# A change to a kernel

A Trainium2 kernel in raw Bass. Each change is traced through the code before it is run; then its result is given, and at the end why.

## The inputs

From the reference program:

~~~python
D_MODEL = 1024
BATCH = 1
SEQ = 512
DEPTH = 1
DEC_BATCH = 1
DEC_SEQ = 1024
PAST_LEN = 128
D_RNN = 1280
N_LRU_BLOCKS = 8
LRU_BLOCK = D_RNN // N_LRU_BLOCKS
LRU_C = 8.0
LRU_CONV_W = 4
LRU_CONV_PAD = (2, 1)
HEAD_DIM = 128
N_HEADS = D_MODEL // HEAD_DIM
N_KV_HEADS = 2
GROUP = N_HEADS // N_KV_HEADS
WINDOW = 128
BLOCK = 128
N_BUCKETS = 32
MAX_DISTANCE = 128
Q_DIM = N_HEADS * HEAD_DIM
KV_DIM = N_KV_HEADS * HEAD_DIM
D_FF = 3 * D_MODEL
FFN_CONV_W = 3
FFN_CONV_PAD = (1, 1)
ALPHA = (2.0 * DEPTH) ** 0.25
BETA = (8.0 * DEPTH) ** -0.25
LN_EPS = 1e-5
NEG_INF = -1e30
SPLIT_SIZES = (D_RNN, D_RNN, Q_DIM, KV_DIM, KV_DIM, D_MODEL, D_MODEL)
SPLIT_IDX = tuple(sum(SPLIT_SIZES[:i + 1]) for i in range(len(SPLIT_SIZES) - 1))
D_IN = sum(SPLIT_SIZES)
V_OFF = 2 * D_RNN + Q_DIM + KV_DIM
kernel_name = "hybrid_rglru_swa_encoder"
~~~

The reference program's inputs, by name, type and shape:

~~~text
x_prompt: float32 [1, 512, 1024]
x_sample: float32 [1, 1024, 1024]
rel_table: float32 [32, 8]
w_in: float32 [1, 1024, 6144]
b_in: float32 [1, 6144]
w_lru_conv: float32 [1, 4, 1280]
b_lru_conv: float32 [1, 1280]
w_rg_a: float32 [1, 2, 8, 160, 160]
b_rg_a: float32 [1, 2, 8, 160]
w_rg_x: float32 [1, 2, 8, 160, 160]
b_rg_x: float32 [1, 2, 8, 160]
lru_lambda: float32 [1, 2, 1280]
w_lru_out: float32 [1, 1280, 1024]
attn_sink: float32 [1, 8]
w_attn_out: float32 [1, 1024, 1024]
w_o: float32 [1, 1024, 1024]
b_o: float32 [1, 1024]
ln1_g: float32 [1, 1024]
ln1_b: float32 [1, 1024]
w_up: float32 [1, 1024, 6144]
b_up: float32 [1, 6144]
w_ffn_conv: float32 [1, 3, 6144]
b_ffn_conv: float32 [1, 6144]
w_down: float32 [1, 3072, 1024]
b_down: float32 [1, 1024]
ln2_g: float32 [1, 1024]
ln2_b: float32 [1, 1024]
~~~

## The kernel

This version passes the check below. Parts that the changes do not touch are left out, as marked.

~~~python
import math
from contextlib import ExitStack, contextmanager
import numpy as np
import concourse.bass as bass
from concourse import mybir
F32 = mybir.dt.float32
F32R = mybir.dt.float32r
ALU = mybir.AluOpType
ACT = mybir.ActivationFunctionType
P = 128
D_MODEL = 1024
KD = D_MODEL // P
D_RNN = 1280
BLOCKS = 8
BLOCK_CH = D_RNN // BLOCKS
REST = BLOCK_CH - P
HALF = P // REST
RT = BLOCKS + BLOCKS // HALF
# ... lines 19 to 36 left out
TMAX = max(SEQS)
COLS = {}
_at = 0
for _name, _n in (("b_u", RT), ("b_g", RT), ("conv_b", RT), ("conv_w", 4 * RT), ("lam", 2 * RT),
                  ("b_gate", 4 * BLOCKS), ("b_gate_rest", BLOCKS), ("b_qkv", 12), ("b_mix", 16),
# ... lines 42 to 93 left out
def build(nc, A, out):
    ctx = ExitStack()
    with ctx:
# ... lines 97 to 123 left out
        lam_t = [small[:, 160 + 2 * RT * i:160 + 2 * RT * (i + 1)] for i in range(4)]
# ... lines 125 to 128 left out
        narrow_yr = [place(f"YR{n}1", [P, RT - BLOCKS, SEQS[1]], F32R) for n in "HL"]
# ... lines 130 to 144 left out
        gelu_g = place("gelu_g", [P, TMAX])
# ... lines 146 to 149 left out
        gelu_gr = place("gelu_gr", [P, TMAX])
        sigr = [place(f"sigr{i}", [P, TMAX]) for i in range(4)]
# ... lines 152 to 173 left out
        YR = [[place(f"YR{n}", [P, RT - BLOCKS, TMAX], F32R) for n in "HL"], narrow_yr]
# ... lines 175 to 225 left out
        gs_dram = scratch("gs_dram", (BLOCKS, 96, GATEW))
# ... lines 227 to 254 left out
        slab_done = sem("slab_done")
        cols_in = sem("cols_in")
        consts_in = sem("consts_in")
        consts_ready = sem("consts_ready")
# ... lines 259 to 262 left out
        exp_lam = sem("exp_lam")
# ... lines 264 to 266 left out
        x_landed = [sem(f"x_landed{i}") for i in range(KD // 2)]
# ... lines 268 to 281 left out
        q_ready = of_each("q_ready")
# ... lines 283 to 354 left out
                    assert self.count - before == per, (self.count - before, per)
                self.turns = 0
                self.count = before + n * per
        def end_phase(eng, number, wait=True):
            eng.drain().then_inc(phase_end, 1)
            if wait:
                eng.wait_ge(phase_end, 3 * number)
        def chunks(T):
            return range(T // CH)
        def is_short(T):
            return 2 * T <= TMAX
        def side(buf, jj, T):
            at = (jj % 2) * T if is_short(T) else 0
            return buf[:, at:at + T]
        def side_user(h, jj, T):
            back = 2 if is_short(T) else 1
            k = HALF * h + jj - back
            return None if k < 0 else 5 * (k // HALF) + k % HALF
        REST_TILE = HALF
        order_lru = [("u", 0, REST_TILE), ("u", 0, 0), ("u", 0, 1),
# ... lines 375 to 381 stand in the diff
                     ("gates", 1, 3), ("g", 1, 3)]
        slab_at = {e: i for i, e in enumerate(order_lru)}
        proj_at = {e: i for i, e in enumerate([e for e in order_lru if e[0] != "gates"])}
        channel_at = {e[1:]: i for i, e in enumerate([e for e in order_lru if e[0] == "u"])}
        def feature_tile(h, jj):
            return BLOCKS + h if jj == REST_TILE else HALF * h + jj
        def behind_gates(h, jj):
            at = slab_at[("gates", h, jj)] + 1
            out = []
            while at < len(order_lru) and order_lru[at][0] != "gates":
                out.append(order_lru[at])
                at += 1
            return out
        phases = ["lru", "attn", "mlp"]
        def out_before(q):
            return sum(T // P // 2 for T in SEQS[:q])
        def end_of(q, phase):
            return q * len(phases) + phases.index(phase) + 1
        def gate_banks(T):
            return 4 if is_short(T) else 2
        def gate_bank(i, T):
            return 4 + i % 4 if is_short(T) else 4 + 2 * (i % 2)
        def stack_rests(eng, q, T, h, jj):
            eng.wait_ge(u_split[q], channel_at[(h, REST_TILE)] + 1)
# ... lines 406 to 408 left out
        def move_rest_gates(eng, q, T, h, jj):
            eng.wait_ge(gate_evac[q], 5 * (HALF * h + jj + 1) + gate_banks(T))
            for m in range(4):
                eng.dma_start(sigr[m][REST * jj:REST * (jj + 1), 0:T],
# ... lines 413 to 417 left out
        def store_y(eng, q, T, h, jj):
            tile, number = feature_tile(h, jj), 5 * h + jj
            eng.wait_ge(y_ready[q], number + 2)
            eng.dma_start(yh_dram[q][tile, :, :], tau[number % 2][1][:, 0:T]).then_inc(y_stored[q], 16)
            eng.dma_start(yl_dram[q][tile, :, :], tau[number % 2][0][:, 0:T]).then_inc(y_stored[q], 16)
        with nc.Block() as block:
            @block.sync
            def _(sp):
                def load(s, slot, src, width=D_MODEL):
                    sp.wait_ge(split_done, s + 1)
                    sp.dma_start(raw[slot][:, 0:width], src).then_inc(raw_in[slot], 16)
                def save(s, slot, width=D_MODEL):
                    sp.wait_ge(split_done, s + 3)
                    sp.dma_start(w_split[s, :, :, 0:width], slabs[0][slot][:, :, 0:width].bitcast(F32)).then_inc(
                        w_saved[slot] if slot < 5 else wo_saved, 16)
                def fetch(free, s, slot, width=D_MODEL):
                    sp.wait_ge(slab_done, free)
                    sp.dma_start(slabs[1][slot][:, :, 0:width].bitcast(F32), w_split[s, :, :, 0:width]).then_inc(w_landed[slot], 16)
                def moves_of_block(q, T, h, jj):
                    if jj == 0:
# ... lines 438 to 460 stand in the diff
                def two_at_a_time(phase, array, width, width_ahead, between=lambda: None):
                    s0 = first_slab(0, phase)
                    for k in range(2):
                        load(s0 + k, k, array[k, :, :], width)
                        save(s0 + k - 2, k, width_ahead)
                        if phase == "attn" and order_lru[s0 + k - 2][0] == "gates":
                            sp.dma_start(gs_dram[blk, :, :], gs[:, :].bitcast(F32)).then_inc(gs_saved, 16)
                    between()
                    with sp.Fori(0, SLABS[phase] // 2 - 1) as i:
                        for k in range(2):
                            load(s0 + 2 * i + k + 2, k, array[2 * i + k + 2, :, :], width)
                            save(s0 + 2 * i + k, k, width)
                def load_y(q, T):
                    sp.wait_ge(y_stored[q], 32 * (RT + 1))
                    sp.wait_ge(slab_done, first_slab(q, "y_lru") + 2)
                    for i in range(BLOCKS // 2):
                        for dst, src in zip(X[q], (yh_dram, yl_dram)):
                            for k in (2 * i, 2 * i + 1):
                                sp.dma_start(dst[:, k, 0:T].bitcast(F32), src[q][k, :, :]).then_inc(y_in[i][q], 16)
                    if q:
                        for dst, src in zip(YR[q], (yh_dram, yl_dram)):
                            sp.dma_start(dst[:, :, 0:T].bitcast(F32), src[q][BLOCKS:RT, :, :].rearrange("k p t -> p k t")).then_inc(y_in[4][q], 16)
# ... lines 483 to 493 left out
                with sp.Fori(0, NG - 1) as i:
# ... lines 495 to 499 left out
                for slot in range(5):
                    sp.wait_ge(w_saved[slot], 16 * TOTAL[0][slot])
                sp.wait_ge(wo_saved, 16 * 6)
                sp.wait_ge(gs_saved, 16 * BLOCKS)
                T = SEQS[1]
                mlp_end = first_slab(0, "mlp") + 12 * (NG - 1) + 3
                last_gates = None
                for n, (kind, h, jj) in enumerate(order_lru):
                    s = first_slab(1, "lru") + n
                    if n < 4:
                        if n == 3:
                            sp.wait_ge(x_split, 2 * KD)
                        free = mlp_end + (7, 8, 11, 11)[n]
                    else:
                        free = s - 4 + 3
                    fetch(free, n, slot_of(1, "lru", n), width_of[n])
                    if kind == "gates":
                        blk = HALF * h + jj
                        if blk:
                            sp.wait_ge(slab_done, last_gates + 3)
                        last_gates = s
# ... lines 521 to 526 stand in the diff
                    for n in range(SLABS[phase]):
                        free = first_slab(1, phase) + n - 4 + 3
                        if (phase, n) == ("y_lru", 3):
                            load_y(1, T)
                        fetch(free, FIRST[phase] + n, slot_of(1, phase, n), width)
                        if (phase, n) in WITH:
                            k = WITH.index((phase, n))
                            sp.wait_ge(phase_end, 3 * end_of(1, "attn"))
                            fetch(free, FIRST["w_o"] + k, slot_of(1, "w_o", k))
                fetch(first_slab(1, "mlp") - SLABS["w_o"] - 4 + 3, FIRST["w_o"] + 6, slot_of(1, "w_o", 6))
                fetch(first_slab(1, "w_o") + 2, FIRST["w_o"] + 7, slot_of(1, "w_o", 7))
                s0 = first_slab(1, "mlp")
                for n in range(12):
                    if n == 1:
                        sp.wait_ge(res_taken[1], T // P - 2)
                    if n == 2:
                        sp.wait_ge(res_taken[1], T // P)
                    first_use = SLOT[n] not in SLOT[:n]
                    fetch(s0 + (2 if first_use and n > 2 else 3 - SLABS["w_o"] if first_use else n - slot_user(n) + 3),
                          FIRST["mlp"] + n, SLOT[n])
                with sp.Fori(0, NG - 1) as i:
# ... lines 548 to 550 left out
            def _(pool):
                order = Order(pool, pool_step)
                pool.sem_inc(split_done, 2)
                def split(s, slot, landed, width, saves):
                    pool.wait_ge(raw_in[slot], landed)
                    pool.wait_ge(slab_done, s + 1)
# ... lines 557 to 571 left out
                if True:
                    q, T = 0, SEQS[0]
                    s0 = first_slab(q, "lru")
                    gate = 0
                    for n, (kind, h, jj) in enumerate(order_lru):
                        ins = split(s0 + n, n % 2, 16 * ((s0 + n) // 2 + 1), GATEW if kind == "gates" else D_MODEL,
                                    use(0, "lru", n) - 1)
                        if kind == "gates":
                            order(ins)
                            gate += 1
                            ins = split_stack(16 * (BLOCKS * q + gate))
# ... lines 583 to 592 left out
                    for k in range(KD):
                        pool.wait_ge(raw_in[k % 2], landed(s0, k // 2, 0))
                        if k < 2:
                            pool.wait_ge(slab_done, first_slab(q, "y_lru") + SLABS["y_lru"] + 2)
                        elif k < 6:
                            pool.wait_ge(slab_done, s0 + 2)
# ... lines 599 to 605 left out
                    def split_mlp(s, n, landed, free, saves):
                        slot = SLOT[n]
                        pool.wait_ge(raw_in[n % 2], landed)
                        pool.wait_ge(slab_done, free)
# ... lines 610 to 641 left out
            def _(pe):
                pe.sem_inc(slab_done, 2)
# ... lines 644 to 664 left out
                def project(group, T, phase, n, nk=KD, rhs=x_rhs, ready=None, g=0):
                    slab_in(q, phase, n, g)
                    product(group, T, nk, slab_lhs(slot_of(q, phase, n)), rhs, ready).then_inc(slab_done, 1)
                for q, T in enumerate(SEQS):
                    s0 = first_slab(q, "lru")
                    def proj(e, ready=None):
                        p, n = proj_at[e], slab_at[e]
                        pe.wait_ge(proj_evac[q], p + 1)
                        project(p % 2, T, "lru", n, ready=ready)
                    def gates(h, jj):
                        n = slab_at[("gates", h, jj)]
                        blk = HALF * h + jj
                        slab_in(q, "lru", n)
                        if q:
                            pe.wait_ge(stack_in, 16 * (BLOCKS + blk + 1))
# ... lines 680 to 683 left out
                        for m in range(5):
# ... lines 685 to 695 left out
                            last.then_inc(gate_full[q] if m < 4 else slab_done, 1)
                    for e in order_lru[AHEAD if q else 0:]:
                        if e[0] == "gates":
                            gates(e[1], e[2])
# ... lines 700 to 719 left out
                    for kv in range(KV):
# ... lines 721 to 761 left out
                        def mixture_gates(n, side):
                            if n * per_block >= FILLS[kv]:
                                return
                            f = n * per_block + (side if per_block == 2 else 0)
                            c = 0 if per_block == 2 else side
                            slab = FILL_AT[kv] + f
                            if side == 0:
                                pe.wait_ge(mix_taken[q], MIX_AT[kv] + n * per_block)
                            slab_in(q, "attn", slab)
                            for k in range(KD):
                                for i, (wl, xl) in enumerate(((0, 0), (0, 1), (1, 0))):
                                    last = nc.tensor.matmul(ps[:, 2 + side, :],
# ... lines 774 to 776 left out
                            if per_block == 2 or side == 1:
                                last.then_inc(slab_done, 1)
# ... lines 779 to 820 left out
                    def y_rhs(t, kk, c):
                        if kk < BLOCKS:
                            return x_rhs(t, kk, c)
                        return YR[q][t][:, kk - BLOCKS, c * CH:(c + 1) * CH]
                    def y_ready_of(kk):
                        if kk % 2 == 0:
                            pe.wait_ge(y_in[kk // 2][q], 64 if kk < BLOCKS else 32)
                    def y_product(m, part):
                        return product(m % 2, T, RT, slab_lhs(slot_of(q, "y_lru", m)), y_rhs, y_ready_of, part)
                    for m in range(2):
                        slab_in(q, "y_lru", m)
                        y_product(m, range(BLOCKS))
                    for m in range(2):
                        y_product(m, range(BLOCKS, RT)).then_inc(slab_done, 1)
                    for m in range(2, KD):
                        pe.wait_ge(prod_taken[q], m + 1)
                        slab_in(q, "y_lru", m)
                        y_product(m, range(RT)).then_inc(slab_done, 1)
# ... lines 839 to 855 left out
                    def turn_back(side, k):
                        g = side * KD + k
                        if k >= 2:
                            pe.wait_ge(x1_made[q], g - 1)
                        for t in range(nt // 2):
                            last = nc.tensor.transpose(ps[:, 4 + 2 * side + k % 2, t * P:(t + 1) * P],
                                                       acc[:, side * nt // 2 + t, k * P:(k + 1) * P], ident[:, :])
# ... lines 863 to 872 left out
                    for tt in range(nt // 2, nt):
# ... lines 874 to 878 left out
                        for k in range(KD):
                            last = mixed_out(tt, k)
                            if tt == nt - 1:
                                last.then_inc(slab_done, 1)
# ... lines 883 to 895 left out
                    def up_half(n, side):
                        at = side * TH
                        dst = ps[:, 2 * n + at // CH, at % CH:at % CH + TH]
                        slab_in(q, "mlp", n)
                        turns = BACK_AT[1] if n == 1 and side == 0 else ()
                        for k in range(KD):
# ... lines 902 to 905 left out
                            pe.wait_ge(x1_split[q], KD * side + k + 1)
# ... lines 907 to 921 left out
                    def down(g, first):
                        for kk in range(FG):
                            for tt in range(first):
# ... lines 925 to 930 left out
                                if tt == nt - 1:
                                    last.then_inc(slab_done, 1)
                                elif kk == FG - 1:
                                    last.then_inc(down_full[q], 1)
                        for tt in range(first, nt):
# ... lines 936 to 939 left out
                            for kk in range(FG):
                                last = down_part(g, tt, kk)
                                if tt == nt - 1:
                                    last.then_inc(slab_done, 1)
# ... lines 944 to 949 left out
                    up_half(0, 1).then_inc(slab_done, 1)
                    up_half(1, 1).then_inc(slab_done, 1)
# ... lines 952 to 970 left out
            def _(act):
                order = Order(act, act_step)
                A1 = nc.scalar.activation
                def psum(group, T):
                    return ps[:, 2 * group:2 * group + T // CH, :].rearrange("p a b -> p (a b)")
                def gate_psum(i, T):
                    first = gate_bank(i, T)
                    return ps[:, first:first + T // CH, :].rearrange("p a b -> p (a b)")
                def load_x(q, first=0, end=KD // 2):
                    for i in range(first, end):
                        act.dma_start(x_in[q][:, 2 * i:2 * i + 2, 0:SEQS[q]],
                                      A[f"xT{q}"][2 * i:2 * i + 2, :, :].rearrange("k p t -> p k t")).then_inc(x_landed[i], 16)
                def head_of_x(q, k):
                    act.wait_ge(x_landed[k // 2], 16 * (q + 1))
                    A1(X[q][0][:, k, 0:SEQS[q]], x_in[q][:, k, 0:SEQS[q]], ACT.Copy).then_inc(x_head_done, 1)
                load_x(0, 0, 2)
                act.dma_start(cols[:, :], A["cols"]).then_inc(cols_in, 16)
                load_x(0, 2)
                act.dma_start(onehot[:, :], A["onehot"]).then_inc(consts_in, 16)
                act.dma_start(rel_tab[:, :], A["rel_tab"]).then_inc(consts_in, 16)
                act.dma_start(ident[:, :], A["ident"]).then_inc(consts_in, 16)
                for q, T in enumerate(SEQS):
                    for s, n in ((proj_evac, 2), (gate_evac, gate_banks(T)), (rest_moved, 64), (y_stored, 32)):
                        act.sem_inc(s[q], n)
                    if q == 0:
# ... lines 996 to 1008 stand in the diff
                    def take_projection(e, dst, func, b):
                        n = proj_at[e]
                        act.wait_ge(slab_done, s0 + slab_at[e] + 3)
                        A1(dst, psum(n % 2, T), func, bias=b).then_inc(proj_evac[q], 1)
                    def take_channels(h, jj):
                        e, k = ("u", h, jj), HALF * h + jj
                        tile, number = feature_tile(h, jj), channel_at[(h, jj)]
                        if number:
                            act.wait_ge(raw_read[q], number)
                        take_projection(e, u_raw[:, 2:T + 2], ACT.Identity, col("b_u", tile))
                        act.wait_ge(proj_evac[q], proj_at[e] + 3)
                        if number == 0:
                            act.wait_ge(pads_clear[q], 2)
                        if jj < REST_TILE and k >= 2:
                            act.wait_ge(input_gated[q], 5 * ((k - 2) // HALF) + (k - 2) % HALF + 1)
                        A1((ur[h] if jj == REST_TILE else u[jj % 2])[:, 0:T], u_raw[:, 0:T], ACT.Identity, scale=col("conv_w", tile),
                           bias=col("conv_b", tile)).then_inc(conv_begun[q], 1)
                    def take_gelu(h, jj):
                        last = 5 * (h - 1) + HALF if jj == REST_TILE else side_user(h, jj, T)
                        if last is not None and last >= 0:
                            act.wait_ge(y_ready[q], last + 2)
                        take_projection(("g", h, jj), gelu_gr[:, 0:T] if jj == REST_TILE else side(gelu_g, jj, T),
# ... lines 1031 to 1037 stand in the diff
                            A1(tau[n % 2][d][:, 0:T], r[d], ACT.Tanh, scale=decay_n[:, bass.ds(d * RT + tile, 1)]).then_inc(decay_done[q], 1)
# ... lines 1039 to 1045 stand in the diff
                                act.wait_ge(rest_moved[q], 64 * (HALF * h + jj + 2))
                            A1(square(d, T), r[d], ACT.Square).then_inc(decay_done[q], 1)
                    def roots(h, jj):
                        n = 5 * h + jj
                        for d in range(2):
                            act.wait_ge(q_ready[q], 2 * n + d + 1)
                            A1(tau[n % 2][d][:, 0:T], tau[n % 2][d][:, 0:T], ACT.Sqrt).then_inc(root_done[q], 1)
                    take("u", 0, REST_TILE)
                    take("u", 0, 0)
                    stack_rests(act, q, T, 0, 0)
                    if q == 0:
                        make_constants()
                    take("u", 0, 1)
                    if q == 0:
                        act.wait_ge(rel_saved, 16)
                        act.wait_ge(consts_ready, 2)
                    for h in range(2):
                        for jj in range(HALF):
                            blk = HALF * h + jj
                            last = side_user(h, jj, T)
                            for m in range(4):
                                act.wait_ge(gate_full[q], 4 * blk + m + 1)
                                if last is not None:
                                    act.wait_ge(scan_done[q], 2 * last + 4)
                                A1(side(sig[m], jj, T), gate_psum(5 * blk + m, T), ACT.Sigmoid,
                                   bias=col("b_gate", 8 * m + blk)).then_inc(gate_evac[q], 1)
                            act.wait_ge(slab_done, s0 + slab_at[("gates", h, jj)] + 3)
                            act.wait_ge(rest_moved[q], 64 * (blk + 1))
                            A1(sig_rest[:, 0:T], gate_psum(5 * blk + 4, T), ACT.Sigmoid,
# ... lines 1075 to 1086 stand in the diff
                            if jj < HALF - 1:
                                for e in behind_gates(h, jj):
# ... lines 1089 to 1100 stand in the diff
                    if q:
                        act.wait_ge(cleared, 1)
                        act.drain()
                    act.sem_inc(up_evac[q], 2)
                    s0 = first_slab(q, "attn")
                    nb = T // P
                    per_block = 2 // len(chunks(T))
                    def mix_gate(m, slab, src):
                        act.wait_ge(slab_done, slab + 3)
                        if m >= 2:
                            act.wait_ge(mix_stored[m % 2][q], 16 * (m // 2))
                        A1(mix_out[m % 2][:, 0:T], src, ACT.Identity, bias=col("b_mix", m)).then_inc(mix_taken[q], 1)
                    def store_mix_gate(m):
                        act.wait_ge(mix_taken[q], m + 1)
                        act.dma_start(gate_dram[q][m, :, :], mix_out[m % 2][:, 0:T]).then_inc(mix_stored[m % 2][q], 16)
                    for kv in range(KV):
                        if kv:
                            act.wait_ge(scores_out[q], GROUP * nb * kv)
                        act.wait_ge(rel_stored, 16)
                        act.dma_start(bias[:, :, :], bass.AP(rel_dram.tensor, kv * GROUP * P * RELW + P - 1,
                                                             [[RELW - 1, P], [P * RELW, GROUP], [1, BAND]])).then_inc(bias_in[q], 16)
                        for n in range(6):
                            g = 6 * kv + n
                            act.wait_ge(slab_done, s0 + KV_AT[kv] + n + 3)
# ... lines 1125 to 1130 left out
                            if n >= 2:
                                A1(qkv[g % 2][:, 0:T], src, ACT.Identity, scale=SCALE,
                                   bias=q_bias[:, GROUP * kv + n - 2:GROUP * kv + n - 1]).then_inc(qkv_evac[q], 1)
                            else:
                                A1(qkv[g % 2][:, 0:T], src, ACT.Identity,
# ... lines 1136 to 1138 left out
                        def exps(n):
# ... lines 1140 to 1143 left out
                            for hd in range(GROUP):
                                A1(probs[blk % 2][:, hd, 0:(hi - lo) * P], probs[blk % 2][:, hd, 0:(hi - lo) * P], ACT.Exp,
                                   bias=stat[:, 4 + hd:5 + hd], accum_out=stat[:, 8 + hd:9 + hd]).then_inc(act_step, 1)
                                order.count += 1
                            A1(stat[:, 12:16], stat[:, 16:20], ACT.Exp).then_inc(exp_done[q], 1)
                        def fills(n):
                            return [MIX_AT[kv] + f for f in range(n * per_block, min(FILLS[kv], (n + 1) * per_block))]
                        def heads_of(n):
# ... lines 1152 to 1156 left out
                            for i in range(hi - lo):
                                act.wait_ge(probs_turned[q], before + i + 1)
                                A1(PTH[:, i, :], ps[:, 4 + i, :], ACT.Copy).then_inc(pt_head[q], 1)
# ... lines 1160 to 1166 left out
                            A1(AOH[blk % 2][:, :], ps[:, 7, :], ACT.Copy).then_inc(ao_head[q], 1)
# ... lines 1168 to 1188 left out
                    for dst, src in zip(YR[q], (yh_dram, yl_dram)) if q == 0 else ():
                        act.dma_start(dst[:, :, 0:T].bitcast(F32), src[q][BLOCKS:RT, :, :].rearrange("k p t -> p k t")).then_inc(y_in[4][q], 16)
# ... lines 1191 to 1198 left out
                    def sigmoid(i):
                        act.wait_ge(gate_loaded[i % 2][q], 16 * (i // 2 + 1))
                        A1(gate_in[q][i % 2][:, 0:T], gate_in[q][i % 2][:, 0:T], ACT.Sigmoid).then_inc(gate_ready[q], 1)
# ... lines 1202 to 1224 left out
                    for tt in range(4):
                        if tt % 2 == 0:
                            act.wait_ge(slab_done, s0 + 1 + tt // 2)
# ... lines 1228 to 1231 left out
                    def normalise_token_tile(tt):
                        stat = ln_stat(tt % 4)
                        act.wait_ge(norm_ready[q], tt + 1)
                        A1(acc[:, tt, :], acc[:, tt, :], ACT.Identity, scale=stat[:, 3:4],
                           bias=stat[:, 4:5]).then_inc(normed[q], 1)
                    def take_back(half):
                        for k in range(KD):
# ... lines 1239 to 1242 left out
                            A1(x1[g % 2][:, 0:TH], ps[:, 4 + 2 * half + k % 2, 0:TH], ACT.Identity, scale=col("ln1_g", k),
                               bias=col("ln1_b", k)).then_inc(x1_made[q], 1)
                    for tt in range(nt):
# ... lines 1246 to 1250 left out
                        A1(ln_stat(tt % 4)[:, 2:3], ln_stat(tt % 4)[:, 1:2], ACT.Sqrt).then_inc(std_ready[q], 1)
# ... lines 1252 to 1259 left out
                    with act.Fori(0, NG) as g:
                        for n in range(FG):
                            for k, dst in enumerate((v_raw, g_raw)):
                                act.wait_ge(slab_done, s0 + 12 * g + 2 * n + k + 3)
                                act.wait_ge(conv_done[q], 2 * FG * g + 2 * n + k + 1)
                                A1(dst[:, 1:T + 1], psum(k, T), ACT.Identity,
                                   bias=col("b_up", FT * k + FG * g + n)).then_inc(up_evac[q], 1)
                            act.wait_ge(conv_done[q], 2 * FG * g + 2 * n + 4)
                            A1(g_conv[:, 0:T], g_conv[:, 0:T], ACT.Gelu_apprx_tanh).then_inc(gelu_done[q], 1)
# ... lines 1269 to 1279 left out
                    for tt in range(nt):
                        stat = small[:, sm + 8 * (tt % 2):sm + 8 * (tt % 2) + 8]
                        act.wait_ge(mean2[q], tt + 1)
                        order(A1(squares[:, :], acc[:, tt, :], ACT.Square, bias=stat[:, 1:2], accum_out=stat[:, 4:5]))
                        A1(stat[:, 2:3], stat[:, 4:5], ACT.Sqrt, scale=1.0 / D_MODEL, bias=eps).then_inc(std2[q], 1)
# ... lines 1285 to 1295 left out
            def _(dve):
# ... lines 1297 to 1303 left out
                def log_sigmoid_of_lambda():
                    lam = cols[:, COLS["lam"]:COLS["lam"] + 2 * RT]
                    t0, e, s, s2 = lam_t
                    order(V.tensor_scalar(t0, lam, -1.0, None, ALU.mult))
                    tell(V.tensor_tensor(t0, t0, lam, ALU.max), consts_ready, 1)
                    dve.wait_ge(exp_lam, 1)
                    order(V.tensor_scalar(s, e, 2.0, None, ALU.add))
                    order(V.reciprocal(s, s))
                    order(V.tensor_tensor(s, s, e, ALU.mult))
                    order(V.tensor_tensor(s2, s, s, ALU.mult))
                    terms = 9
                    order(V.tensor_scalar(t0, s2, 1.0 / (2 * terms + 1), None, ALU.mult))
                    for k in range(terms - 1, 0, -1):
                        order(V.scalar_tensor_tensor(out=t0, in0=t0, scalar=1.0 / (2 * k + 1), in1=s2, op0=ALU.add, op1=ALU.mult))
                    order(V.scalar_tensor_tensor(out=t0, in0=t0, scalar=1.0, in1=s, op0=ALU.add, op1=ALU.mult))
                    order(V.tensor_scalar(t0, t0, -2.0, None, ALU.mult))
                    order(V.scalar_tensor_tensor(out=t0, in0=lam, scalar=0.0, in1=t0, op0=ALU.min, op1=ALU.add))
                    order(V.tensor_scalar(decay_p, t0, 8.0, None, ALU.mult))
                    order(V.tensor_scalar(q_bias, cols[:, COLS["b_qkv"]:COLS["b_qkv"] + HEADS], SCALE, None, ALU.mult))
                    tell(V.tensor_scalar(decay_n, t0, -8.0, None, ALU.mult), consts_ready, 2)
# ... lines 1324 to 1327 left out
                for q, T in enumerate(SEQS):
# ... lines 1329 to 1338 left out
                    def convolve(h, jj):
                        number, tile = channel_at[(h, jj)], feature_tile(h, jj)
                        dst = ur[h] if jj == REST_TILE else u[jj % 2]
                        dve.wait_ge(conv_begun[q], number + 1)
                        for k in range(1, 4):
                            ins = V.scalar_tensor_tensor(out=dst[:, 0:T], in0=u_raw[:, k:k + T], scalar=col("conv_w", RT * k + tile),
                                                         in1=dst[:, 0:T], op0=ALU.mult, op1=ALU.add)
                            if k < 3:
                                order(ins)
                            else:
                                tell(ins, raw_read[q], number + 1)
                    def split_channels(h, jj):
                        src, head, tail = (ur[h], ur_head, ur_tail) if jj == REST_TILE else (u[jj % 2], u_head, u_tail)
                        order(V.tensor_copy(head[:, 0:T], src[:, 0:T]))
                        tell(V.tensor_tensor(tail[:, 0:T], src[:, 0:T], head[:, 0:T].bitcast(F32), ALU.subtract),
                             u_split[q], channel_at[(h, jj)] + 1)
                    def decay_steps(h, jj, r, i, chan):
                        n = 5 * h + jj
                        order(V.tensor_tensor(i[0], i[0], chan[:, 0:T], ALU.mult))
                        tell(V.tensor_tensor(i[1], i[1], chan[:, 0:T], ALU.mult), input_gated[q], n + 1)
                        for d in range(2):
                            dve.wait_ge(decay_done[q], 6 * n + 5 + d)
# ... lines 1361 to 1367 stand in the diff
                            dve.wait_ge(root_done[q], 2 * n + d + 1)
                            order(V.tensor_tensor(i[d], i[d], tau_j[d], ALU.mult))
# ... lines 1370 to 1411 stand in the diff
                        dve.drain()
                    for s, n in ((prod_taken, 2), (mix_split, 2), (conv_done, 2), (down_added, 1)):
                        dve.sem_inc(s[q], n)
                    nb = T // P
                    for kv in range(KV):
                        def split_values():
                            dve.wait_ge(v_turned[q], kv + 1)
                            vps = ps[:, TURN_BANK[kv]:TURN_BANK[kv] + T // CH, :].rearrange("p a b -> p (a b)")
                            vh, vl = (z[:, 0:nb, :].rearrange("p a b -> p (a b)") for z in (VH, VL))
                            order(V.tensor_copy(vh, vps))
                            tell(V.tensor_tensor(vl, vps, vh.bitcast(F32), ALU.subtract), v_split[q], kv + 1)
                        if kv == 0:
                            split_values()
                        for n in range(1, 6):
                            g = 6 * kv + n
                            hd, tl = (QH[:, n - 2, 0:T], QL[:, n - 2, 0:T]) if n >= 2 else (KH[:, 0:T], KL[:, 0:T])
                            if kv:
                                dve.wait_ge(scores_full[q], GROUP * nb)
                            dve.wait_ge(qkv_evac[q], g + 1)
                            order(V.tensor_copy(hd, qkv[g % 2][:, 0:T]))
# ... lines 1432 to 1436 left out
                        def shift(n):
# ... lines 1438 to 1445 left out
                            for hd in range(GROUP):
                                dve.wait_ge(scores_full[q], GROUP * blk + hd + 1)
                                tell(V.tensor_tensor_reduce(out=probs[blk % 2][:, hd, 0:w], in0=ps[:, hd % 2, 0:w],
                                                            in1=bias[:, hd, off:off + w], scale=1.0, scalar=NEG,
# ... lines 1450 to 1490 left out
                    for m in range(KD):
                        dve.wait_ge(slab_done, s0 + m + 3)
# ... lines 1493 to 1499 left out
                    for m in range(KD):
                        mixed = gate_in[q][m % 2][:, 0:T]
                        dve.wait_ge(slab_done, s0 + m + 3)
# ... lines 1503 to 1530 left out
                    def add_residual(tt):
                        if tt < nt - 1:
                            dve.wait_ge(mixed_full[q], tt + 1)
                        else:
                            dve.wait_ge(slab_done, s0 + KD + 2)
# ... lines 1536 to 1571 left out
                    def pair(g, n):
# ... lines 1573 to 1584 left out
                        if n == 0:
                            dve.wait_ge(slab_done, s0 + 12 * g + 2)
# ... lines 1587 to 1589 left out
                    def wait_down(g, tt):
                        if tt < nt - 1:
                            dve.wait_ge(down_full[q], (nt - 1) * g + tt + 1)
                        else:
                            dve.wait_ge(slab_done, s0 + 12 * g + 14)
# ... lines 1595 to 1624 left out
                    for tt in range(nt):
# ... lines 1626 to 1629 left out
                        tell(V.tensor_tensor_reduce(out=acc[:, tt, :], in0=ps[:, bank:bank + 2, :].rearrange("p a b -> p (a b)"),
                                                    in1=acc[:, tt, :], scale=1.0, scalar=0.0, op0=ALU.add, op1=ALU.add,
# ... lines 1632 to 1654 left out
def kernel(**inputs):
# ... lines 1656 to 1661 left out
    def tiles(v):
        b = v.reshape(*v.shape[:-1], BLOCKS, BLOCK_CH)
        rest = b[..., P:].reshape(*v.shape[:-1], RT - BLOCKS, P)
# ... lines 1665 to 1667 left out
    gates = np.concatenate([a["w_rg_a"][0], a["w_rg_x"][0]])
    main, rest = gates[:, :, :P], gates[:, :, P:]
    def gate_rows(g):
        return np.concatenate([g[..., :P].transpose(1, 2, 0, 3).reshape(BLOCKS, -1, 4 * P),
                               g[..., P:].transpose(1, 2, 0, 3).reshape(BLOCKS, -1, 4 * REST)], axis=2)
# ... lines 1673 to 1686 left out
    parts = {
# ... lines 1688 to 1690 left out
        "b_gate": per_feature(b_rg[..., :P]), "b_gate_rest": b_rg[..., P:].transpose(0, 2, 1).reshape(P, BLOCKS),
# ... lines 1692 to 1713 left out
    aps = {k: nc.dram_tensor(k, v.shape, F32, kind="ExternalInput").ap() for k, v in arrays.items()}
    outs = [nc.dram_tensor(f"y{q}", (T, D_MODEL), F32, kind="ExternalOutput").ap() for q, T in enumerate(SEQS)]
# ... lines 1716 to 1719 left out
~~~

## The check

Each version is built for the chip and then run in the instruction-level simulator with its race detector on. The run must end, and the outputs must be finite and agree with the reference within bounds. A version can fail by a data race, a semaphore race, a deadlock, NaN or inf, wrong values, a read of memory that it has not written, or a refusal by the build. The simulator fills memory that was never written with NaN and refuses most reads of bytes that still belong to an earlier tile. The race detector takes semaphore waits and drains, with what follows from them, as order. Queue order serves between TensorE's matmuls and transposes, except in the row-tile case below; on another engine it does not order a compute instruction's write after an earlier compute instruction's read, whatever the distance. It also counts as data races, when nothing orders them, two engines on one PSUM bank and 32-partition quadrant, reads included; two matmuls from different row tiles of one tiling mode into one bank and quadrant; and two Pool instructions in which different Q7 cores both read or both write the same 16 partitions, the cores being counted from each operand's start partition. A wait on an engine's compute instruction covers its earlier compute instructions. Most reads of SBUF or PSUM bytes last written under another tensor's name are refused, padding included.

## Change 1, to the kernel above

~~~diff
--- before.py
+++ after.py
@@ -375,7 +375,7 @@
                      ("gates", 0, 0), ("g", 0, 0), ("u", 0, 2), ("g", 0, REST_TILE),
                      ("gates", 0, 1), ("g", 0, 1), ("u", 0, 3),
                      ("gates", 0, 2), ("g", 0, 2), ("u", 1, 0),
-                     ("gates", 0, 3), ("g", 0, 3), ("u", 1, REST_TILE), ("u", 1, 1),
+                     ("gates", 0, 3), ("u", 1, REST_TILE), ("g", 0, 3), ("u", 1, 1),
                      ("gates", 1, 0), ("g", 1, 0), ("u", 1, 2),
                      ("gates", 1, 1), ("g", 1, 1), ("u", 1, 3),
                      ("gates", 1, 2), ("g", 1, 2), ("g", 1, REST_TILE),
@@ -438,23 +438,25 @@
                         sp.wait_ge(y_ready[q], 5 * h + 1)
                     move_rest_gates(sp, q, T, h, jj)
                     stack_rests(sp, q, T, h, jj + 1)
-                    if jj:
-                        store_y(sp, q, T, h, jj - 1)
                 T = SEQS[0]
                 width_of = [GATEW if e[0] == "gates" else D_MODEL for e in order_lru]
                 for n, (kind, h, jj) in enumerate(order_lru):
+                    if kind == "gates" and jj:
+                        moves_of_block(0, T, h, jj - 1)
                     if kind == "gates":
                         load(n, n % 2, A["w_gate"][HALF * h + jj, :, :], GATEW)
                         sp.dma_start(gs_raw[:, :], A["w_gate_rest"][HALF * h + jj, :, :]).then_inc(stack_in, 16)
                     else:
                         load(n, n % 2, A["w_" + kind][feature_tile(h, jj), :, :])
+                    if n == 2:
+                        sp.wait_ge(x_landed[KD // 2 - 1], 16)
                     if n >= 2:
                         save(n - 2, n % 2, width_of[n - 2])
                         if order_lru[n - 2][0] == "gates":
                             blk = HALF * order_lru[n - 2][1] + order_lru[n - 2][2]
                             sp.dma_start(gs_dram[blk, :, :], gs[:, :].bitcast(F32)).then_inc(gs_saved, 16)
-                    if kind == "gates" and jj:
-                        moves_of_block(0, T, h, jj - 1)
+                    if kind == "gates" and jj > 1:
+                        store_y(sp, 0, T, h, jj - 2)
                     if (kind, h, jj) == ("g", 1, 0):
                         stack_rests(sp, 0, T, 1, 0)
                 blk = BLOCKS - 1
@@ -521,6 +523,8 @@
                         sp.dma_start(gs[:, :].bitcast(F32), gs_dram[blk, :, :]).then_inc(stack_in, 16)
                         if jj:
                             moves_of_block(1, T, h, jj - 1)
+                        if jj > 1:
+                            store_y(sp, 1, T, h, jj - 2)
                     if (kind, h, jj) == ("g", 1, 0):
                         stack_rests(sp, 1, T, 1, 0)
                 for phase, width in (("attn", D_MODEL), ("y_lru", SLAB), ("y_attn", D_MODEL)):
@@ -996,13 +1000,13 @@
                         for k in range(KD):
                             head_of_x(0, k)
                         act.wait_ge(cols_in, 16)
+                        act.wait_ge(consts_ready, 1)
+                        A1(lam_t[1], lam_t[0], ACT.Exp, scale=-1.0).then_inc(exp_lam, 1)
                     def make_constants():
                         act.wait_ge(rel_mm, 1)
                         A1(rel_row[:, :], ps[0:HEADS, 7, :], ACT.Copy).then_inc(rel_evac, 1)
                         act.wait_ge(rel_evac, 1)
                         act.dma_start(rel_rows[:, :], rel_row[:, :]).then_inc(rel_saved, 16)
-                        act.wait_ge(consts_ready, 1)
-                        A1(lam_t[1], lam_t[0], ACT.Exp, scale=-1.0).then_inc(exp_lam, 1)
                     def repeat_rows():
                         act.dma_start(rel_dram[:, :, :], bass.AP(rel_rows.tensor, 0, [[RELW, HEADS], [0, P], [1, RELW]])).then_inc(rel_stored, 16)
                     s0 = first_slab(q, "lru")
@@ -1031,7 +1035,7 @@
                                         ACT.Gelu_apprx_tanh, col("b_g", feature_tile(h, jj)))
                     def take(kind, h, jj):
                         take_channels(h, jj) if kind == "u" else take_gelu(h, jj)
-                    def decays(h, jj, r, between=lambda: None):
+                    def decays(h, jj, r):
                         n, tile = 5 * h + jj, feature_tile(h, jj)
                         for d in range(2):
                             act.wait_ge(y_stored[q], 32 * n)
@@ -1039,7 +1043,6 @@
                         for d in range(2):
                             act.wait_ge(decay_done[q], 6 * n + d + 1)
                             A1(r[d], r[d], ACT.Exp, scale=decay_p[:, bass.ds(d * RT + tile, 1)]).then_inc(decay_done[q], 1)
-                        between()
                         for d in range(2):
                             act.wait_ge(decay_done[q], 6 * n + d + 3)
                             if d and jj < REST_TILE and not is_short(T):
@@ -1075,12 +1078,17 @@
                                bias=col("b_gate_rest", blk)).then_inc(gate_evac[q], 1)
                             if jj == HALF - 1:
                                 move_rest_gates(act, q, T, h, jj)
+                            if h and jj == 0:
+                                roots(0, REST_TILE)
+                                store_y(act, q, T, 0, HALF - 1)
                             act.wait_ge(gate_evac[q], 5 * blk + 2 + gate_banks(T))
                             decays(h, jj, [side(r, jj, T) for r in sig[0:2]])
                             if jj == HALF - 1:
                                 store_y(act, q, T, h, jj - 1)
                             if h and jj == 0:
                                 store_y(act, q, T, 0, REST_TILE)
+                            if h == 0 and jj == HALF - 1:
+                                take("u", 1, REST_TILE)
                             roots(h, jj)
                             if q == 0 and blk == 1:
                                 repeat_rows()
@@ -1089,12 +1097,12 @@
                                     take(*e)
                         take("g", h, HALF - 1)
                         act.wait_ge(rest_moved[q], 64 * (HALF * h + HALF + 1))
-                        decays(h, REST_TILE, [r[:, 0:T] for r in sigr[0:2]],
-                               (lambda: take("u", 1, REST_TILE)) if h == 0 else (lambda: None))
-                        roots(h, REST_TILE)
-                        store_y(act, q, T, h, HALF - 1)
+                        decays(h, REST_TILE, [r[:, 0:T] for r in sigr[0:2]])
                         if h == 0:
                             take("u", 1, 1)
+                        else:
+                            roots(1, REST_TILE)
+                            store_y(act, q, T, 1, HALF - 1)
                     store_y(act, q, T, 1, REST_TILE)
                     act.wait_ge(y_stored[q], 32 * (RT + 1))
                     end_phase(act, end_of(q, "lru"))
@@ -1361,7 +1369,7 @@
                             tau_d = tau[n % 2][d][:, 0:T]
                             tell(V.scalar_tensor_tensor(out=tau_d, in0=square(d, T), scalar=1.0, in1=tau_d, op0=ALU.add, op1=ALU.mult),
                                  q_ready[q], 2 * n + d + 1)
-                    def recur(h, jj, r, i, gate, between=lambda: None):
+                    def recur(h, jj, r, i, gate):
                         n = 5 * h + jj
                         tau_j = [t[:, 0:T] for t in tau[n % 2]]
                         for d in range(2):
@@ -1370,42 +1378,42 @@
                             o, a, b = (z if d == 0 else z[:, ::-1] for z in (tau_j[d], r[d], i[d]))
                             tell(V.tensor_tensor_scan(o, a, b, 0.0, ALU.mult, ALU.add), scan_done[q], 2 * n + d + 3)
                         order(V.tensor_tensor(tau_j[0], tau_j[0], tau_j[1], ALU.add))
-                        between()
                         dve.wait_ge(proj_evac[q], proj_at[("g", h, jj)] + 3)
                         order(V.tensor_tensor(tau_j[0], tau_j[0], gate, ALU.mult))
                         dve.wait_ge(y_stored[q], 32 * (n + 1))
                         order(V.tensor_copy(tau_j[1].bitcast(F32R), tau_j[0]))
                         tell(V.tensor_tensor(tau_j[0].bitcast(F32R), tau_j[0], tau_j[1], ALU.subtract),
                              y_ready[q], n + 2)
-                    def begin_second_half():
-                        convolve(1, REST_TILE)
-                        split_channels(1, REST_TILE)
+                    if q == 0:
+                        log_sigmoid_of_lambda()
                     convolve(0, REST_TILE)
                     split_channels(0, REST_TILE)
                     convolve(0, 0)
                     split_channels(0, 0)
-                    if q == 0:
-                        log_sigmoid_of_lambda()
                     convolve(0, 1)
                     for h in range(2):
                         for jj in range(HALF):
                             blk = HALF * h + jj
-                            if blk < BLOCKS - 1:
+                            if blk < BLOCKS - 1 and blk != HALF:
                                 dve.wait_ge(slab_done, s0 + slab_at[("gates", h, jj)] + 3)
                                 split_channels((blk + 1) // HALF, (blk + 1) % HALF)
                             dve.wait_ge(gate_evac[q], 5 * blk + 5 + gate_banks(T) - 1)
                             r_i = [side(z, jj, T) for z in sig]
                             decay_steps(h, jj, r_i[0:2], r_i[2:4], u[jj % 2])
-                            recur(h, jj, r_i[0:2], r_i[2:4], side(gelu_g, jj, T),
-                                  begin_second_half if blk == HALF - 1 else (lambda: None))
+                            if blk == HALF - 1:
+                                convolve(1, REST_TILE)
+                                split_channels(1, REST_TILE)
+                            recur(h, jj, r_i[0:2], r_i[2:4], side(gelu_g, jj, T))
                             if jj < HALF - 1 and blk + 2 < BLOCKS:
                                 convolve((blk + 2) // HALF, (blk + 2) % HALF)
                         dve.wait_ge(rest_moved[q], 64 * (HALF * h + HALF + 1))
                         r_i = [z[:, 0:T] for z in sigr]
                         decay_steps(h, REST_TILE, r_i[0:2], r_i[2:4], ur[h])
-                        recur(h, REST_TILE, r_i[0:2], r_i[2:4], gelu_gr[:, 0:T])
                         if h == 0:
                             convolve(1, 1)
+                            dve.wait_ge(slab_done, s0 + slab_at[("gates", 1, 0)] + 3)
+                            split_channels(1, 1)
+                        recur(h, REST_TILE, r_i[0:2], r_i[2:4], gelu_gr[:, 0:T])
                     end_phase(dve, end_of(q, "lru"))
                     if q:
                         dve.wait_ge(cleared, 1)
~~~

### Trace

1. The hunks in order.
   - `order_lru`: `("u",1,REST)` moves ahead of `("g",0,3)`.
   - SP, q=0: `moves_of_block` goes before the load, `store_y(jj-2)` goes after the save, and an `x_landed` wait is added at n=2.
   - SP, q=1: `store_y(jj-2)` follows the moves.
   - ACT constants: the `exp_lam` Exp moves ahead of `make_constants`.
   - ACT `decays`: it loses `between`.
   - ACT loop: `roots(0,REST)` and `store_y(0,3)` move into block (1,0), after its sigmoids. `take("u",1,REST)` goes between `decays(0,3)` and `roots(0,3)`.
   - DVE: `recur` loses `between`, and the lambda work goes first. `convolve/split(1,REST)` goes before `recur(0,3)`. `convolve(1,1)` and `split(1,1)` go before `recur(0,REST)`.

2. Projection order. The slabs are now 13 gates03, 14 u1R, 15 g03, 16 u11, 17 gates10. The projection numbers are u1R=10, g03=11, u11=12. PE waits `proj_evac >= p+1` with a seed of 2, so p=12 needs evacuation 10 done. ACT takes u1R, then g03, then u11, which is the same order. `channel_at` stays at (1,0)=5, (1,R)=6, (1,1)=7. Banks and counts agree.

3. Can `take("u",1,REST)` hang? It waits `raw_read >= 6`, which `convolve(1,0)` gives at the end of DVE block 2. It needs slab 14, and PE reaches that after gates03. DVE then waits `conv_begun >= 7` after `decay_steps(0,3)`. The ACT decays of (0,3) come before this take, so neither side waits on the other.

4. Does `split_channels(1,REST)` overwrite `ur_head`/`ur_tail` too early? DVE block 3 begins with `wait_ge(slab_done, ... gates(0,3) + 3)`. The stack consumed by those gates came from `ur_head`, so its DMA reads are already over. `ur[1]` differs from `ur[0]`, which `decay_steps(0,REST)` still reads. This closes.

5. Stores. `y_stored` is seeded with 32. SP stores tiles 0 and 1 at gates 02 and 03. ACT stores tile 2 after `decays(0,3)`. `decays(0,REST)`, n=4, needs 128, which is tiles 0..2. `recur(4)` needs 160, which is tile 3, and ACT issues that store in block (1,0) after `roots(0,REST)`. `decays(1,0)`, n=5, also needs 160 and stands after that store. Each `store_y` waits `y_ready[number+2]`, and that recurrence itself waited for the previous store, so increments stay ordered.

6. SP at slab 20 (gates11) waits `y_ready >= 6` before its load. That needs `recur(0,REST)`, whose inputs are slabs 0..17 plus tile 3's store. Slab 17 and the stack for (1,0), issued at n=18, precede it in SP order. For n=7, `gate_evac` of block 0 needs no slab after 3. No cycle is found. At n=2 the `x_landed` wait meets loads ACT issues at the very start.

7. DVE `split_channels(1,1)` overwrites `u_head` after `slab_done` of gates(1,0), its reader. `convolve(1,1)` waits `conv_begun >= 8`. ACT's `take("u",1,1)` waits `raw_read >= 7`, given by `convolve(1,REST)`, and `input_gated >= 4`, given by `decay_steps(0,3)`. Both precede. Block 4 skips its own split, matching `blk != HALF`.

8. Constants. ACT waits `consts_ready >= 1`, told by the first steps of `log_sigmoid_of_lambda`, now first on DVE. DVE then waits `exp_lam`, which ACT gives before any take. No loop arises. DVE's wait for the columns is in lines left out.

9. The moved `roots(0,REST)` carried a wait: `act.wait_ge(q_ready[q], 2*n+d+1)`, that is 9 and 10 for n=4. That wait told ACT that DVE had read `square(0,T)` and `square(1,T)` for tile (0,REST). In the old order it came before any instruction of block (1,0). Which instruction now runs ahead of it?

10. ACT now runs `decays(0,REST)`, which writes `square(0)` and `square(1)`, then `take("u",1,1)`, the four sigmoids of block 4, `A1(sig_rest[:, 0:T], ...)`, and only then `roots(0,REST)`. The definition of `square` is left out. Its guard is printed: for `d` = 1, main tile, long T, `act.wait_ge(rest_moved[q], 64*(HALF*h+jj+2))`. For block 3 that is 320, seed 64 plus four blocks of 64, which means the rest-gate DMAs out of `sig_rest` have landed. Such a wait protects a write over the source of those DMAs. It is needless for short T, and the REST case has just waited for the same count. The destination `sigr` cannot be meant, since it collects live gates across blocks. So for T=1024 `square(1,T)` is evidently `sig_rest`.

11. Is the `sig_rest` sigmoid of block 4 ordered after DVE's read `in0=square(1,T)` in `decay_steps(0,REST)`? The waits ahead of it, one at a time:
   - `gate_full >= 17..20` and `slab_done` of gates(1,0). PE needs `u_split` of (1,0), which is DVE block 3's start, and the stack. SP's stack waits `u_split >= 7`, told by `split_channels(1,REST)`, before `recur(0,3)`.
   - `scan_done >= 2*3+4 = 10`, the second scan of `recur(0,3)`, before `decay_steps(0,REST)`.
   - `rest_moved >= 64*5 = 320`, already met before `decays(0,REST)`.
   - `raw_read >= 7` and `input_gated >= 4`, both earlier on DVE.
   None follows the DVE read. PE's slab 16 needs `proj_evac` and Pool's split of that slab, and SP's slabs 17 and 18 need only Pool and PE progress.

12. The read needs ACT's own squares, so ACT is past them while DVE is still working through two halves. With gates(1,0) ready, ACT may write `sig_rest` while DVE reads it. Nothing holds the write behind the read, whatever the timing. In the next blocks `roots(h,jj)` still precedes the next sigmoids, so only this boundary is open. At the second half's end, `roots(1,REST)` follows `decays(1,REST)` with no sigmoid between.

13. Weighing. No count or cycle fault appears. The exposed place is `sig_rest`: ACT's write for block (1,0) is unordered with DVE's read of `square(1,T)` for (0,REST) at the long length. It rests on the aliasing inferred from the `rest_moved` guard. The forecast is a data race in SBUF, with clobbered squares as its consequence in values.

Verdict before the run: it fails with a data race (chance of passing: 17 in 100).

### Result

The version failed with a data race.

~~~text
RaceCondition: Single-core race (core 0)
WRITE(sig_rest_84) without proper synchronization with prior op READ(sig_rest_84) which is DVE instruction #119, but this WRITE is only synchronized with DVE instructions through #111.
Prior Instruction I-15537 : DVE TensorScalarPtr wait:S[decay_done_0]>=30 out=[dt.float32@tau01_79_set:[[1024, 128], [1, 1024]]] in=[dt.float32@sig_rest_84_set:[[1024, 128], [1, 1024]], 1, dt.float32@tau01_79_set:[[1024, 128], [1, 1024]]] op0=AluOpType.add reverse0=False op1=AluOpType.mult reverse1=False apply_transpose=False is_tensor_scalar_addr=False is_scalar_tensor_tensor=True is_tensor_tensor_scan=False negate_second_output=False  update:S[q_ready_0]++1
Current Instruction I-13272 : ACT Activation wait:S[rest_moved_0]>=320 out=[dt.float32@sig_rest_84_set:[[1024, 128], [1, 1024]]] in=[dt.float32@ps_set+2048:[[4096, 128], [1, 1024]], dt.float32@cols_49_set+126:[[422, 128], [1, 1]], 1, 0] func=ActivationFunctionType.Sigmoid  update:S[gate_evac_0]++1
~~~

## Trying a fix

Steps 9 to 12 found this fault. DVE #119 is the `q_ready_0` read of `sig_rest` as `square(1,T)` for (0,REST); ACT's block (1,0) sigmoid, waiting `rest_moved_0` >= 320, is ordered only through DVE #111. It needs `q_ready` at 10, previously supplied by `roots(0, REST_TILE)`.

~~~diff
--- before.py
+++ after.py
@@ -1075,4 +1075,6 @@
                             act.wait_ge(slab_done, s0 + slab_at[("gates", h, jj)] + 3)
                             act.wait_ge(rest_moved[q], 64 * (blk + 1))
+                            if h and jj == 0:
+                                act.wait_ge(q_ready[q], 2 * HALF + 2)
                             A1(sig_rest[:, 0:T], gate_psum(5 * blk + 4, T), ACT.Sigmoid,
                                bias=col("b_gate_rest", blk)).then_inc(gate_evac[q], 1)
~~~

The count 10 is told by the DVE instruction that reads `square(1,T)`, so the overwrite follows it. DVE reaches that tell before `convolve(1, 1)` and its wait for the gates of (1,0), and its inputs come from earlier ACT work, so no cycle is seen. The moved roots stay in place. The remaining risk is a fault in the second half or at the short length that this race hid, including left-out buffer aliases. Chance of passing: 83 in 100.

The patched version passed the check.

The pass confirms that waiting for `q_ready` at 10 removes the race and adds no deadlock in the simulator; the patched version was not run on a chip. The patch cures the fault and leaves the change's order in place. It gives up the overlap of that one sigmoid with the DVE's squares work. At the short length, the place of `square(1,T)` is left out, so the wait may be needless there. Calling `roots(0, REST_TILE)` before the sigmoid would also supply the order; no run tested that.

## Why change 1 failed

The deciding rule is that an engine's write over bytes that another engine reads earlier must be ordered after that read, by semaphore waits or drains, directly or through what follows from them. The check states what it takes as order, and the Trainium skill's architecture overview calls unsynchronised concurrent access to one memory a real hazard. Before the change, the wait inside `roots(h, REST_TILE)` stood ahead of all of block (1,0) and protected these lines. On a chip the DVE could read sigmoids in place of squares and corrupt the recurrence (not run).

The trace in hindsight. Steps 9 to 12 decided it and hold: the lost early wait for 10, then each remaining wait followed to DVE work before the read. Recounted against the code: slabs 13 to 17, projections 10 to 12, `y_stored` 128 and 160, `scan_done` 10, `rest_moved` 320, `raw_read` 6 and 7, `input_gated` 4.

Step 10 inferred the alias of `square(1,T)` from a guard because the definition is left out. The message confirms it for T = 1024. No second fault showed. The patched version's pass supports the absence of hangs claimed in steps 3, 6 and 8, in the simulator only.

To carry over. When a consumer call such as `roots` is moved later on its engine, list the waits it carried and check every write it now follows for buffers those waits protected, including scratch reused under a helper such as `square`.
